# A change to a kernel

A Trainium2 kernel in Tile for eight cores. Each change is traced through the code before it is run; then its result is given, and at the end why.

## The inputs

From the reference program:

~~~python
D_MODEL = 1024
BATCH = 1
SEQ = 1024
DEPTH = 1
DEC_BATCH = 1
DEC_SEQ = 1024
PAST_LEN = 128
HEAD_DIM = 64
A_GROUPS = ((128, 1), (512, 4), (2048, 16))
A_HEADS_PER_GROUP = 4
A_HEADS = A_HEADS_PER_GROUP * len(A_GROUPS)
A_WIDTH = A_HEADS * HEAD_DIM
A_OUT = A_HEADS_PER_GROUP * HEAD_DIM
A_QBLOCK = 64
B_HEADS = 8
B_WIDTH = B_HEADS * HEAD_DIM
GRID_W = 64
NA_ROWS = 8
NA_COLS = 16
NA_QROWS = 8
NA_QCOLS = 16
ROPE_THETA = 500000.0
ROPE_DIMS = HEAD_DIM // 4
D_FF = 4 * D_MODEL
IN_COLS = 3 * A_WIDTH + 3 * B_WIDTH + 2 * D_MODEL
LN_EPS = 1e-5
DEEPNORM_ALPHA = (2.0 * DEPTH) ** 0.25
DEEPNORM_BETA = (8.0 * DEPTH) ** -0.25
NEG_INF = -1e30
kernel_name = "hybrid_dilated_neighbourhood_encoder"
_drawn_inputs = setup_float32
def setup_float32(seed: int = 0) -> dict:
    key = jax.random.key(0)
    ks = jax.random.split(key, 16)
    def nrm(k, shape, scale):
        return jax.random.normal(k, shape, jnp.float32) * scale
    return {
        'x_prompt': nrm(ks[0], (BATCH, SEQ, D_MODEL), 1.0),
        'x_sample': nrm(ks[1], (DEC_BATCH, DEC_SEQ, D_MODEL), 1.0),
        'w_in': nrm(ks[2], (DEPTH, D_MODEL, IN_COLS), D_MODEL ** -0.5),
        'b_gate': nrm(ks[3], (DEPTH, 2, D_MODEL), 0.1),
        'w_branch_a': nrm(ks[4], (DEPTH, A_OUT, D_MODEL), A_OUT ** -0.5),
        'w_branch_b': nrm(ks[5], (DEPTH, B_WIDTH, D_MODEL), B_WIDTH ** -0.5),
        'w_out': nrm(ks[6], (DEPTH, D_MODEL, D_MODEL), DEEPNORM_BETA * D_MODEL ** -0.5),
        'rel_pos_bias': nrm(ks[7], (DEPTH, B_HEADS, 2 * NA_ROWS - 1, 2 * NA_COLS - 1), 0.1),
        'ln1_g': 1.0 + nrm(ks[8], (DEPTH, D_MODEL), 0.02),
        'ln1_b': nrm(ks[9], (DEPTH, D_MODEL), 0.02),
        'w_ff1': nrm(ks[10], (DEPTH, D_MODEL, D_FF), D_MODEL ** -0.5),
        'b_ff1': nrm(ks[11], (DEPTH, D_FF), 0.02),
        'w_ff2': nrm(ks[12], (DEPTH, D_FF, D_MODEL), DEEPNORM_BETA * D_FF ** -0.5),
        'b_ff2': nrm(ks[13], (DEPTH, D_MODEL), 0.02),
        'ln2_g': 1.0 + nrm(ks[14], (DEPTH, D_MODEL), 0.02),
        'ln2_b': nrm(ks[15], (DEPTH, D_MODEL), 0.02),
    }
def setup_float32(seed=0):
    import zlib
    import numpy as np
    out = dict(_drawn_inputs(seed))
    spreads = {}
    factors = {'b_gate': 25.655,
     'rel_pos_bias': 8.0,
     'ln1_g': 7.681,
     'ln1_b': 7.326,
     'b_ff1': 19.572,
     'b_ff2': 120.487,
     'ln2_g': 24.19,
     'ln2_b': 23.892}
    for name, (base, spread) in spreads.items():
        noise = np.random.default_rng([zlib.crc32(name.encode()), seed]).standard_normal(out[name].shape)
        drawn = base * np.exp(spread * noise) if base else spread * noise
        out[name] = jnp.asarray(drawn.astype(out[name].dtype))
    for name, factor in factors.items():
        out[name] = (out[name] * factor).astype(out[name].dtype)
    return out
def setup_inputs():
    return {k: jnp.asarray(v).astype(jnp.bfloat16) for k, v in setup_float32(0).items()}
~~~

## The kernel

This version passes the check below.

~~~python
import numpy as np
import concourse.bass as bass
from concourse import mybir
from concourse.kernels.custom_comms.operand import get_peer_info
from concourse.libnrt import PhysicalAddress, logical_to_physical_core_id
BF = mybir.dt.bfloat16
F32 = mybir.dt.float32
ACT = mybir.ActivationFunctionType
ALU = mybir.AluOpType
NEG = -1e30
ALPHA = 2.0 ** 0.25
EPS = 1e-5
RG = [list(range(8))]
PW = 48
FA = 102
def input_shard_spec():
    return {}
def _np_bf16(a):
    import ml_dtypes
    return np.ascontiguousarray(np.asarray(a, dtype=np.float32).astype(ml_dtypes.bfloat16))
CCOLS = [(0, 23), (8, 31), (24, 31), (40, 24)]
CLO = [8, 0, 0, 0]
def _consts():
    half = 8
    inv = 500000.0 ** (-np.arange(half, dtype=np.float64) / half)
    ang = np.arange(1024, dtype=np.float64)[None, :] * inv[:, None]
    C = np.ones((128, 1024))
    S = np.zeros((128, 1024))
    for b in (0, 64):
        C[b:b + 8] = np.cos(ang)
        C[b + 8:b + 16] = np.cos(ang)
        S[b:b + 8] = -np.sin(ang)
        S[b + 8:b + 16] = np.sin(ang)
    rope = np.concatenate([C, S], 1)
    ident = np.eye(128)
    R = np.zeros((128, 128))
    for b in (0, 64):
        for i in range(8):
            R[b + i + 8, b + i] = 1
            R[b + i, b + i + 8] = 1
    p = np.arange(128)[:, None]
    kk = np.arange(256)[None, :]
    m0 = np.where(np.abs(kk - 64 - p) <= 64, 0, NEG)
    m1a = np.where(np.abs(kk - p) <= 64, 0, NEG)
    m1b = np.where(np.abs(kk - 128 - p) <= 64, 0, NEG)
    k1 = np.arange(128)[None, :]
    m2 = np.where((k1 % 2) == (p % 2), 0, NEG)
    small = np.concatenate([ident, R, m0, m1a, m1b, m2, ident[::-1]], 1)
    mb = []
    for Rr in range(2):
        for Cc in range(4):
            r = 8 * Rr + p // 16
            c = 16 * Cc + p % 16
            c0, n = CCOLS[Cc]
            kr = (4 * Rr + np.arange(12))[None, :, None]
            kc = (c0 + np.arange(n))[None, None, :]
            wr = np.clip(r - 4, 0, 8)[:, :, None]
            wc = np.clip(c - 8, 0, 48)[:, :, None]
            ok = (kr >= wr) & (kr < wr + 8) & (kc >= wc) & (kc < wc + 16)
            mb.append(np.where(ok, 0, NEG).reshape(128, -1))
    maskb = np.concatenate(mb, 1)
    return _np_bf16(rope), _np_bf16(small), _np_bf16(maskb)
def kernel(tc, ins, outs):
    nc = tc.nc
    rope_c, small_c, maskb_c = _consts()
    rope_d = nc.inline_tensor(rope_c, name="rope_c")
    small_d = nc.inline_tensor(small_c, name="small_c")
    maskb_d = nc.inline_tensor(maskb_c, name="maskb_c")
    TB = maskb_c.shape[1]
    win = ins["w_in"][0].rearrange("(k p) f -> p k f", p=128)
    stgA = nc.dram_tensor("stgA", [1024, FA], F32)
    stgB = nc.dram_tensor("stgB", [1024, 128], BF)
    rbA = nc.dram_tensor("rbA", [8, 128, FA], F32)
    rbB = nc.dram_tensor("rbB", [8, 128, 128], BF)
    vbd = nc.dram_tensor("vbd", [1024, 128], BF)
    rpbd = nc.dram_tensor("rpbd", [2, 24 * PW], BF)
    from contextlib import ExitStack
    es = ExitStack()
    with es:
        P = es.enter_context(tc.tile_pool(name="persist", bufs=1))
        PS = es.enter_context(tc.tile_pool(name="ps", bufs=1, space=bass.MemoryType.PSUM))
        def ps_mm(shape, dt=F32):
            return PS.tile(shape, dt, tag="mm", name="mm", bufs=2)
        def ps_s(shape, dt=F32):
            return PS.tile(shape, dt, tag="s", name="s", bufs=3)
        def ps_t(shape, dt=BF):
            return PS.tile(shape, dt, tag="t", name="t", bufs=2)
        def ps_v(shape, dt=F32):
            return PS.tile(shape, dt, tag="v", name="v", bufs=1)
        small = P.tile([128, 1280], BF, name="small")
        xown = P.tile([128, 2, 1024], BF, name="xown")
        vecs = P.tile([128, 64], F32, name="vecs")
        hb = P.tile([128, 16], F32, name="hb")
        x1T = P.tile([128, 8, 256], BF, name="x1T")
        halfc = P.tile([128, 1], F32, name="halfc")
        ident = small[:, 0:128]
        Rm = small[:, 128:256]
        m0 = small[:, 256:512]
        m1 = [small[:, 512:768], small[:, 768:1024]]
        m2 = small[:, 1024:1152]
        J = small[:, 1152:1280]
        M = es.enter_context(tc.tile_pool(name="mid", bufs=1))
        KB = 1024
        wout = M.tile([128, 8, 1024], BF, name="wout", offset=0)
        mergedT = M.tile([128, 8, 256], BF, name="mergedT", offset=16 * KB)
        wbr = M.tile([128, 6, 1024], BF, name="wbr", offset=20 * KB)
        attnT = M.tile([128, 6, 256], BF, name="attnT", offset=32 * KB)
        sg = M.tile([128, 8, 512], BF, name="sg", offset=35 * KB)
        E = ExitStack()
        EP = E.enter_context(tc.tile_pool(name="early", bufs=1))
        WX = E.enter_context(tc.tile_pool(name="wgx", bufs=1))
        E1 = ExitStack()
        EA = E1.enter_context(tc.tile_pool(name="early1", bufs=1, side="right"))
        xs = WX.tile([128, 8, 1024], BF, name="xs", offset=0)
        xT = EA.tile([128, 8, 1024], BF, name="xT")
        wqkv = EA.tile([128, 8, 960], BF, name="wqkv")
        rope = EA.tile([128, 2048], BF, name="rope")
        maskb = EA.tile([128, TB], BF, name="maskb")
        Eb = EA.tile([128, 2, 16 * PW], BF, name="Eb")
        Er = EA.tile([128, 2, 16 * PW], BF, name="Er")
        rp = EA.tile([2, 24, PW], BF, name="rp")
        vBn = EA.tile([128, 8, 128], BF, name="vBn")
        xoT = EP.tile([128, 8, 256], BF, name="xoT")
        Tb = EP.tile([128, 2, TB], BF, name="Tb")
        vecr = EP.tile([64, 128], BF, name="vecr")
        q01 = EP.tile([128, 1024], BF, name="q01")
        k01 = EP.tile([128, 1024], BF, name="k01")
        q2 = EP.tile([64, 1024], BF, name="q2")
        k2 = EP.tile([64, 1024], BF, name="k2")
        qB = EP.tile([128, 1024], BF, name="qB")
        kB = EP.tile([128, 1024], BF, name="kB")
        vg0 = EP.tile([128, 9, 64], BF, name="vg0")
        vg1 = EP.tile([128, 8, 64], BF, name="vg1")
        vg2 = EP.tile([128, 8, 64], BF, name="vg2")
        vB = EP.tile([128, 16, 128], BF, name="vB")
        oA = [EP.tile([128, 8, 34], F32, name=f"oA{g}") for g in range(3)]
        oB = EP.tile([128, 8, 128], BF, name="oB")
        rA = EP.tile([128, 8, FA], F32, name="rA")
        rB = EP.tile([128, 8, 128], BF, name="rB")
        def et(shape, dt, tag, bufs=2):
            return EP.tile(shape, dt, tag=tag, name=tag, bufs=bufs)
        es.enter_context(tc.manual_schedule(engines={mybir.EngineType.SP, mybir.EngineType.PE, mybir.EngineType.DVE, mybir.EngineType.Activation}))
        nc.sync.dma_start(small[:, 0:256], small_d[:, 0:256])
        nc.sync.dma_start(rope[:], rope_d[:, :])
        pid = nc.partition_id()
        j = pid % 4
        nc.vector.memset(rp[:], 0.0)
        nc.gpsimd.dma_start(rp[:, 4:19, 8:39], ins["rel_pos_bias"][0, bass.ds(j * 2, 2), :, :])
        nc.gpsimd.dma_start(rpbd[:, :], rp[:].rearrange("h a b -> h (a b)"))
        for h in range(2):
            src = bass.AP(rpbd, h * 24 * PW, [[PW, 8], [1, 16], [1, 16 * PW]])
            nc.gpsimd.dma_start(Er[:, h, :], src)
        if True:
            dps = []
            def ldx(t):
                sl = slice(t * 256, (t + 1) * 256)
                dp = nc.sync.dma_start(xs[:, 2 * t:2 * t + 2, :], ins["x_prompt"][0, sl, :].rearrange("(a p) f -> p a f", p=128),
                                  cond=pid < 4)
                dps.append(dp.ins)
            def lds(t):
                sl = slice(t * 256, (t + 1) * 256)
                ds = nc.scalar.dma_start(xs[:, 2 * t:2 * t + 2, :], ins["x_sample"][0, sl, :].rearrange("(a p) f -> p a f", p=128),
                                         cond=pid > 3)
                tc.declare_no_dep(ds.ins, dps[t], reason="each core runs one of the two loads")
            def ldq(a, off, n, step, w):
                for i in range(n):
                    nc.sync.dma_start(wqkv[:, :, a + i * w:a + (i + 1) * w], win[:, :, bass.ds(j * w + off + i * step, w)])
            ldx(0)
            lds(0)
            ldx(1)
            lds(1)
            ldq(0, 0, 2, 256, 64)
            ldq(128, 768, 2, 256, 64)
            ldx(2)
            ldx(3)
            ldq(256, 512, 2, 768, 64)
            ldq(640, 1536, 3, 256, 64)
            nc.sync.dma_start(small[:, 256:1280], small_d[:, 256:1280])
            ldq(384, 2304, 2, 512, 128)
            ldq(832, 3328, 1, 512, 128)
            nc.sync.dma_start(xown[:, 0, :], ins["x_prompt"][0, bass.ds(pid * 128, 128), :])
            nc.sync.dma_start(xown[:, 1, :], ins["x_sample"][0, bass.ds(pid * 128, 128), :])
            nc.sync.dma_start(vecr[0:16, :], ins["b_gate"][0].rearrange("g (k p) -> (g k) p", p=128))
            nc.sync.dma_start(vecr[16:24, :], ins["ln1_g"][0].rearrange("(k p) -> k p", p=128))
            nc.sync.dma_start(vecr[24:32, :], ins["ln1_b"][0].rearrange("(k p) -> k p", p=128))
            nc.sync.dma_start(vecr[32:64, :], ins["b_ff1"][0].rearrange("(k p) -> k p", p=128))
            nc.sync.dma_start(maskb[:], maskb_d[:, :])
            wg = [WX.tile([128, 2048], BF, name=f"wg{k}", offset=k * 4 * KB) for k in range(8)]
            for k in range(8):
                nc.sync.dma_start(wg[k][:], win[:, k, 3840:5888])
            nc.sync.dma_start(wbr[:, 0:2, :], ins["w_branch_a"][0].rearrange("(k p) f -> p k f", p=128))
            nc.sync.dma_start(wbr[:, 2:6, :], ins["w_branch_b"][0].rearrange("(k p) f -> p k f", p=128))
            nc.sync.dma_start(wout[:], ins["w_out"][0].rearrange("(k p) f -> p k f", p=128))
        cp = [nc.vector.tensor_copy, nc.scalar.copy]
        def xtr(t):
            pts = [ps_mm([128, 4, 128], BF), ps_t([128, 4, 128], BF)]
            for hh in range(2):
                for k in range(4):
                    kk = 4 * hh + k
                    tr = nc.tensor.transpose(pts[hh][:, k, :], xs[:, t, kk * 128:(kk + 1) * 128], ident)
                    tc.add_manual_dep(tr.ins, dps[t // 2].name,
                                      mybir.DependencyInfo(mybir.DependencyClass.Sync, mybir.DependencyReason.DATA),
                                      reason="the other of the two loads")
                cp[hh](xT[:, 4 * hh:4 * hh + 4, t * 128:(t + 1) * 128], pts[hh][:])
        def proj1(a, evac, hf):
            ps = ps_mm([128, 512])
            for k in range(8):
                nc.tensor.matmul(ps[:], wqkv[:, k, a:a + 128], xT[:, k, hf * 512:(hf + 1) * 512],
                                 start=(k == 0), stop=(k == 7))
                if k == 4:
                    flush()
            evac(ps, hf)
        pend = []
        def flush():
            while pend:
                pend.pop(0)[1]()
        def rope_evac(dsts):
            def f(ps, hf):
                sl = slice(hf * 512, (hf + 1) * 512)
                raw = EA.tile([128, 512], BF, tag="raw", name="raw", bufs=2)
                nc.scalar.copy(raw[:], ps[:])
                pend.append([0, lambda: rest(raw, hf, sl)])
            def rest(raw, hf, sl):
                rot = ps_s([128, 512])
                nc.tensor.matmul(rot[:], Rm, raw[:], start=True, stop=True)
                t1 = EA.tile([128, 512], BF, tag="t1", name="t1", bufs=2)
                nc.vector.tensor_mul(t1[:], raw[:], rope[:, hf * 512:(hf + 1) * 512])
                t2 = EA.tile([128, 512], BF, tag="t2", name="t2", bufs=2)
                nc.vector.tensor_mul(t2[:], rot[:], rope[:, 1024 + hf * 512:1024 + (hf + 1) * 512])
                for (p0, n, dst) in dsts:
                    nc.vector.tensor_add(dst[0:n, sl], t1[p0:p0 + n, :], t2[p0:p0 + n, :])
            return f
        def copy_evac(dst, eng):
            def f(ps, hf):
                eng(dst[:, hf * 512:(hf + 1) * 512], ps[:])
            return f
        for hf in range(2):
            for t in range(4 * hf, 4 * hf + 4):
                xtr(t)
                if t == 4:
                    flush()
                if t == 0:
                    lds(2)
                    lds(3)
            proj1(0, rope_evac([(0, 128, q01)]), hf)
            proj1(128, rope_evac([(0, 128, k01)]), hf)
        def vchunk(ps_ap, lhs, a, n):
            for k in range(8):
                nc.tensor.matmul(ps_ap, lhs(k), wqkv[:, k, a:a + n], start=(k == 0), stop=(k == 7))
        psv = ps_mm([128, 8, 64])
        for i in range(1, 8):
            o = 64 + 128 * (i - 1)
            vchunk(psv[:, i, :], lambda k: xT[:, k, o:o + 128], 640, 64)
            if i == 4:
                flush()
        nc.vector.tensor_copy(vg0[:, 1:8, :], psv[:, 1:8, :])
        psv = ps_mm([64, 2, 64])
        for i, o in ((0, 0), (1, 960)):
            vchunk(psv[:, i, :], lambda k: xT[:, k, o:o + 64], 640, 64)
        nc.vector.tensor_copy(vg0[0:64, 0:9:8, :], psv[:])
        def f_v(dst, view, a):
            psv = ps_mm([128, 8, 64])
            for i in range(8):
                for k in range(8):
                    nc.tensor.matmul(psv[:, i, :], view(i, k), wqkv[:, k, a:a + 64], start=(k == 0), stop=(k == 7))
                    if k % 4 == 3:
                        yield 140
            nc.vector.tensor_copy(dst[:], psv[:])
        def f_proj(a, evac):
            for hf in range(2):
                ps = ps_mm([128, 512])
                for k in range(8):
                    nc.tensor.matmul(ps[:], wqkv[:, k, a:a + 128], xT[:, k, hf * 512:(hf + 1) * 512],
                                     start=(k == 0), stop=(k == 7))
                    yield 263
                evac(ps, hf)
        def q_evac(ps, hf):
            for Cc in range(4):
                nc.scalar.copy(qB[:, (hf * 4 + Cc) * 128:(hf * 4 + Cc + 1) * 128].rearrange("p (r c) -> p r c", c=16),
                               ps[:].rearrange("p (r c) -> p r c", c=64)[:, :, 16 * Cc:16 * Cc + 16])
        def f_vB():
            for hf in range(2):
                psv = ps_mm([128, 4, 128])
                for t in range(4):
                    for k in range(8):
                        nc.tensor.matmul(psv[:, t, :], xT[:, k, (hf * 4 + t) * 128:(hf * 4 + t + 1) * 128],
                                         wqkv[:, k, 832:960], start=(k == 0), stop=(k == 7))
                        if k % 4 == 3:
                            yield 280
                nc.vector.tensor_copy(vBn[:, hf * 4:hf * 4 + 4, :], psv[:])
            nc.sync.dma_start(vbd[:, :].rearrange("(t p) f -> p t f", p=128), vBn[:])
            for half in range(4):
                for Cc in range(4):
                    c0, n = CCOLS[Cc]
                    nc.sync.dma_start(vB[0:4 * n, half * 4 + Cc, :],
                                      vbd[:, :].rearrange("(r c) f -> r c f", c=64)[4 * half:4 * half + 4, c0:c0 + n, :])
        offs = {}
        off = 0
        for Rr in range(2):
            for Cc in range(4):
                offs[(Rr, Cc)] = off
                off += 12 * CCOLS[Cc][1]
        def f_bias():
            for h in range(2):
                for q in range(2):
                    ps = ps_mm([128, 8 * PW])
                    nc.tensor.matmul(ps[:], J, Er[:, h, q * 8 * PW:(q + 1) * 8 * PW], start=True, stop=True)
                    nc.scalar.mul(Eb[:, h, q * 8 * PW:(q + 1) * 8 * PW], ps[:], 8.0)
                    yield 200
            for Rr in range(2):
                for Cc in range(4):
                    c0, n = CCOLS[Cc]
                    off = offs[(Rr, Cc)]
                    for h in range(2):
                        ev = Eb[:, h, :].rearrange("p (a b) -> p a b", b=PW)
                        ev = ev[:, 4 - 4 * Rr:16 - 4 * Rr, CLO[Cc]:CLO[Cc] + n]
                        nc.gpsimd.tensor_add(Tb[:, h, off:off + 12 * n].rearrange("p (a b) -> p a b", b=n), ev,
                                             maskb[:, off:off + 12 * n].rearrange("p (a b) -> p a b", b=n))
        def f_xo():
            pvv = ps_t([128, 64], BF)
            nc.tensor.transpose(pvv[:], vecr[:], ident[0:64, 0:64])
            nc.vector.tensor_copy(vecs[:], pvv[:])
            nc.vector.tensor_scalar(hb[:], vecs[:, 0:16], 0.5, None, ALU.mult)
            for s in range(2):
                pt = ps_mm([128, 8, 128], BF)
                for k in range(8):
                    nc.tensor.transpose(pt[:, k, :], xown[:, s, k * 128:(k + 1) * 128], ident)
                    if k % 4 == 3:
                        yield 280
                nc.vector.tensor_copy(xoT[:, :, s * 128:(s + 1) * 128], pt[:])
        def f_gates():
            for f in range(8):
                ps = ps_mm([128, 512])
                th = et([128, 512], BF, "thm", 2)
                for g in range(2):
                    for k in range(8):
                        nc.tensor.matmul(ps[:, g * 256:(g + 1) * 256], wg[k][:, g * 1024 + f * 128:g * 1024 + (f + 1) * 128],
                                         xoT[:, k, :], start=(k == 0), stop=(k == 7))
                        if k % 2 == 1:
                            yield 270
                for g in range(2):
                    nc.scalar.activation(th[:, g * 256:(g + 1) * 256], ps[:, g * 256:(g + 1) * 256], ACT.Tanh,
                                         bias=hb[:, g * 8 + f:g * 8 + f + 1], scale=0.5)
                nc.vector.tensor_scalar(sg[:, f, :], th[:], 0.5, 0.5, ALU.mult, ALU.add)
        fillers = [
            ("vg1", f_v(vg1, lambda i, k: xT[:, k, :].rearrange("p (s r) -> p r s", r=4)[:, i // 2, 128 * (i % 2):128 * (i % 2) + 128], 704)),
            ("qk2", f_proj(256, rope_evac([(0, 64, q2), (64, 64, k2)]))),
            ("vB", f_vB()),
            ("vg2", f_v(vg2, lambda i, k: xT[:, k, :].rearrange("p (m r) -> p r m", r=8)[:, i, :], 768)),
            ("bias", f_bias()),
            ("qB", f_proj(384, q_evac)),
            ("kB", f_proj(512, copy_evac(kB, nc.scalar.copy))),
            ("xo", f_xo()),
            ("gates", f_gates()),
        ]
        done = set()
        credit = [0.0]
        def step():
            name, gen = fillers[0]
            try:
                c = next(gen)
                for p in pend:
                    p[0] += 1
                while pend and pend[0][0] > 3:
                    pend.pop(0)[1]()
                return c
            except StopIteration:
                done.add(name)
                fillers.pop(0)
                return 0
        def fill(ns):
            credit[0] += ns
            while fillers and credit[0] > 0:
                credit[0] -= step()
        def require(*names):
            while not all(n in done for n in names):
                step()
            if names:
                flush()
        def block(q, k, mask, nk, chunks, fin, den, alt=False):
            c = {}
            def s1():
                ps = ps_s([128, nk])
                nc.tensor.matmul(ps[:], q(), k(), start=True, stop=True)
                st = ps
                negm = et([128, 1], F32, "negm", 4)[:, 0:1] if den is None else den[0]
                nc.vector.tensor_tensor_reduce(out=st[:, 0:nk], in0=ps[:], in1=mask, scale=-0.125, scalar=3e38,
                                               op0=ALU.add, op1=ALU.min, accum_out=negm)
                pb = et([128, 384], BF, "pb", 3)
                d = et([128, 1], F32, "den", 4)[:, 0:1] if den is None else den[1]
                nc.scalar.activation(pb[:, 0:nk], st[:, 0:nk], ACT.Exp, scale=-1.0, bias=negm, accum_out=d)
                c["pb"], c["d"] = pb, d
            def s2():
                pb = c["pb"]
                pt = ps_t([128, 3, 128], BF)
                ptb = et([128, 3, 128], BF, "ptb", 3)
                cpy = nc.scalar.copy if alt else nc.vector.tensor_copy
                o = 0
                for ci, (n, v) in enumerate(chunks):
                    nc.tensor.transpose(pt[0:n, ci, :], pb[:, o:o + n], ident)
                    o += n
                if all(ch[0] == chunks[0][0] for ch in chunks):
                    n = chunks[0][0]
                    cpy(ptb[0:n, 0:len(chunks), :], pt[0:n, 0:len(chunks), :])
                else:
                    for ci, (n, v) in enumerate(chunks):
                        cpy(ptb[0:n, ci, :], pt[0:n, ci, :])
                c["ptb"] = ptb
            def s3():
                pv = ps_v([128, 64])
                for ci, (n, v) in enumerate(chunks):
                    nc.tensor.matmul(pv[:], c["ptb"][0:n, ci, :], v, start=(ci == 0), stop=(ci == len(chunks) - 1))
                fin(pv, c["d"])
            return s1, s2, s3
        def finA(g, i):
            def f(pv, d):
                nc.scalar.copy(oA[g][:, i, 0:32].bitcast(BF), pv[:])
                if i == 7:
                    if g == 0:
                        nc.gpsimd.dma_start(stAv[0].rearrange("(b p) f -> p b f", p=128), oA[0][:])
                    elif g == 1:
                        for h in range(2):
                            nc.gpsimd.dma_start(stAv[1][512 * h:512 * h + 512, :].rearrange("(p r) f -> p r f", r=4),
                                                oA[1][:].rearrange("p (r h) f -> p h r f", h=2)[:, h])
                    else:
                        nc.gpsimd.dma_start(stAv[2].rearrange("(p i) f -> p i f", i=8), oA[2][:])
                        exchange_A()
            return f
        def exchange_A():
            with tc.collective(replica_groups=RG, shared_outs=[rbA[:, :, :]], sems=1) as cc:
                (recv,) = cc.sems
                inc = cc.remote_dma_broadcast_einops(rbA[:, :, :].rearrange("a b c -> (a b c)"),
                                                     stgA[:, :].rearrange("a b -> (a b)"),
                                                     remote_sem=recv, rearrange="R (S c) -> S (R c)")
                cc.wait_inc(recv, inc, acquire=[rbA[:, :, :]])
            nc.gpsimd.dma_start(rA[:], rbA[:, :, :].rearrange("r p f -> p r f"))
        def stA(g, i):
            return (oA[g][:, i, 32:33], oA[g][:, i, 33:34])
        def finB(i, h):
            def f(pv, d):
                rc = et([128, 1], F32, "rc", 4)
                nc.vector.reciprocal(rc[:], d)
                nc.vector.tensor_scalar(oB[:, i, 64 * h:64 * h + 64], pv[:], rc[:, 0:1], None, ALU.mult)
                if h == 1:
                    Rr, Cc = i // 4, i % 4
                    dst = stgB[:, :].rearrange("(r c) f -> r c f", c=64)[8 * Rr:8 * Rr + 8, 16 * Cc:16 * Cc + 16, :]
                    nc.sync.dma_start(dst, oB[:, i, :])
            return f
        stAv = [stgA[:, g * 34:(g + 1) * 34] for g in range(3)]
        q1v = q01[64:128, :].rearrange("p (s r) -> p r s", r=4)
        k1v = k01[64:128, :].rearrange("p (s r) -> p r s", r=4)
        q2v = q2[:].rearrange("p (m r) -> p r m", r=8)
        k2v = k2[:].rearrange("p (m r) -> p r m", r=8)
        qBv = qB[:].rearrange("p (b q) -> p b q", q=128)
        kBv = kB[:].rearrange("p (r c) -> p r c", c=64)
        jobs = []
        for i in range(8):
            lo, hi = max(0, 128 * i - 64), min(1024, 128 * i + 192)
            ch = [(64 if c in (0, 8) else 128, vg0[0:64 if c in (0, 8) else 128, c, :]) for c in (i, i + 1)]
            mo = lo - (128 * i - 64)
            jobs.append(((), block(lambda i=i: q01[0:64, 128 * i:128 * i + 128], lambda lo=lo, hi=hi: k01[0:64, lo:hi],
                                   m0[:, mo:mo + hi - lo], hi - lo, ch, finA(0, i), stA(0, i)), 930))
        for i in range(8):
            r, h = i // 2, i % 2
            jobs.append((("vg1",), block(lambda r=r, h=h: q1v[:, r, 128 * h:128 * h + 128], lambda r=r: k1v[:, r, :], m1[h], 256,
                                         [(128, vg1[:, 2 * r, :]), (128, vg1[:, 2 * r + 1, :])], finA(1, i), stA(1, i)), 930))
        for i in range(8):
            jobs.append((("vg2", "qk2"), block(lambda i=i: q2v[:, i, :], lambda i=i: k2v[:, i, :], m2, 128,
                                               [(128, vg2[:, i, :])], finA(2, i), stA(2, i)), 930))
        for Rr in range(2):
            for Cc in range(4):
                c0, n = CCOLS[Cc]
                i = Rr * 4 + Cc
                for h in range(2):
                    o = offs[(Rr, Cc)]
                    ch = [(4 * n, vB[0:4 * n, (Rr + a) * 4 + Cc, 64 * h:64 * h + 64]) for a in range(3)]
                    jobs.append((("vB", "qB", "kB", "bias", "xo"),
                                 block(lambda h=h, i=i: qBv[64 * h:64 * h + 64, i, :],
                                       lambda h=h, Rr=Rr, c0=c0, n=n: kBv[64 * h:64 * h + 64, 4 * Rr:4 * Rr + 12, c0:c0 + n],
                                       Tb[:, h, o:o + 12 * n], 12 * n, ch, finB(i, h), None, alt=(h == 1)), 430))
        e1_open = True
        N = len(jobs)
        for i in range(N + 3):
            w = jobs[min(i, N - 1)][2]
            if i < N:
                require(*jobs[i][0])
                if i >= 24 and e1_open:
                    e1_open = False
                    E1.close()
                    F1C = ExitStack()
                    F1 = F1C.enter_context(tc.tile_pool(name="ff1", bufs=1, side="right", reuse_waits="tile"))
                    wff1 = [F1.tile([128, 4096], BF, name=f"wff1_{k}") for k in range(8)]
                    for k in range(4):
                        nc.sync.dma_start(wff1[k][:], ins["w_ff1"][0, k * 128:(k + 1) * 128, :])
                jobs[i][1][0]()
            fill(w / 2)
            if 0 <= i - 2 < N:
                jobs[i - 2][1][1]()
            fill(w / 2)
            if 0 <= i - 3 < N:
                jobs[i - 3][1][2]()
        with tc.collective(replica_groups=RG, shared_outs=[rbB[:, :, :]], sems=1) as cc:
            (recv,) = cc.sems
            inc = cc.remote_dma_broadcast_einops(rbB[:, :, :].rearrange("a b c -> (a b c)"),
                                                 stgB[:, :].rearrange("a b -> (a b)"),
                                                 remote_sem=recv, rearrange="R (S c) -> S (R c)")
            cc.wait_inc(recv, inc, acquire=[rbB[:, :, :]])
        nc.sync.dma_start(rB[:], rbB[:, :, :].rearrange("r p f -> p r f"))
        for k in range(4, 8):
            nc.sync.dma_start(wff1[k][:], ins["w_ff1"][0, k * 128:(k + 1) * 128, :])
        require("gates")
        st = rA[:].bitcast(BF).rearrange("p r (g f) -> p r g f", f=68)
        stf = rA[:].rearrange("p r (g f) -> p r g f", f=34)
        cf = EP.tile([128, 8, 3], F32, name="cf")
        mm_ = EP.tile([128, 8], F32, name="mmx")
        nc.vector.tensor_copy(cf[:], stf[:, :, :, 32])
        nc.vector.tensor_reduce(mm_[:], cf[:], mybir.AxisListType.X, ALU.min)
        nc.vector.tensor_sub(cf[:], mm_[:].unsqueeze(2).to_broadcast([128, 8, 3]), cf[:])
        nc.scalar.activation(cf[:], cf[:], ACT.Exp)
        dn = EP.tile([128, 8, 3], F32, name="dn")
        nc.vector.tensor_mul(dn[:], cf[:], stf[:, :, :, 33])
        ds_ = EP.tile([128, 8], F32, name="ds_")
        nc.vector.tensor_reduce(ds_[:], dn[:], mybir.AxisListType.X, ALU.add)
        nc.vector.reciprocal(ds_[:], ds_[:])
        nc.vector.tensor_mul(cf[:], cf[:], ds_[:].unsqueeze(2).to_broadcast([128, 8, 3]))
        tg = [EP.tile([128, 8, 64], BF, name=f"tg{g}") for g in range(3)]
        for g in range(3):
            nc.vector.tensor_mul(tg[g][:], st[:, :, g, 0:64], cf[:, :, g].unsqueeze(2).to_broadcast([128, 8, 64]))
        nc.vector.tensor_add(tg[0][:], tg[0][:], tg[1][:])
        nc.vector.tensor_add(tg[0][:], tg[0][:], tg[2][:])
        for s in range(2):
            pt = ps_t([128, 2, 128], BF)
            for k in range(2):
                nc.tensor.transpose(pt[:, k, :], tg[0][:, 4 * s + 2 * k:4 * s + 2 * k + 2, :].rearrange("p a b -> p (a b)"), ident)
            nc.vector.tensor_copy(attnT[:, 0:2, s * 128:(s + 1) * 128], pt[:])
        for s in range(2):
            pt = ps_t([128, 4, 128], BF)
            for k in range(4):
                nc.tensor.transpose(pt[:, k, :], rB[:, 4 * s + k, :], ident)
            nc.vector.tensor_copy(attnT[:, 2:6, s * 128:(s + 1) * 128], pt[:])
        def branch(s, f):
            ps = (ps_mm if f % 2 else ps_s)([128, 256])
            fs = slice(f * 128, (f + 1) * 128)
            ts = slice(s * 128, (s + 1) * 128)
            for k in range(2):
                nc.tensor.matmul(ps[:, 0:128], wbr[:, k, fs], attnT[:, k, ts], start=(k == 0), stop=(k == 1))
            for k in range(2, 6):
                nc.tensor.matmul(ps[:, 128:256], wbr[:, k, fs], attnT[:, k, ts], start=(k == 2), stop=(k == 5))
            tm = P.tile([128, 256], BF, tag="tmb", name="tmb", bufs=2)
            nc.vector.tensor_mul(tm[:].rearrange("p (g t) -> p g t", g=2), ps[:].rearrange("p (g t) -> p g t", g=2),
                                 sg[:, f, :].rearrange("p (g s t) -> p s g t", g=2, s=2)[:, s])
            nc.vector.tensor_add(mergedT[:, f, ts], tm[:, 0:128], tm[:, 128:256])
        for f in range(8):
            branch(0, f)
        for f in range(4):
            branch(1, f)
        E.close()
        L = es.enter_context(tc.tile_pool(name="late", bufs=1, reuse_waits="tile"))
        wff2 = [L.tile([128, 4, 1024], BF, name=f"wff2_{k}") for k in range(8)]
        gb = L.tile([128, 5, 1024], BF, name="gb")
        z = [L.tile([128, 1024], F32, name=f"z{s}") for s in range(2)]
        xh = [L.tile([128, 1024], BF, name=f"xh{s}") for s in range(2)]
        def lt(shape, dt, tag, bufs=2):
            return L.tile(shape, dt, tag=tag, name=tag, bufs=bufs)
        for q in range(8):
            nc.sync.dma_start(wff2[q][:], ins["w_ff2"][0, q * 512:(q + 1) * 512, :].rearrange("(k p) f -> p k f", p=128))
        for i, nm in enumerate(["ln1_g", "ln1_b", "b_ff2", "ln2_g", "ln2_b"]):
            nc.sync.dma_start(gb[:, i, :], ins[nm][0:1, :].to_broadcast([128, 1024]))
        nc.gpsimd.memset(halfc[:], -0.5)
        def ln_stats(zt):
            stt = lt([128, 2, 6], F32, "stt")
            for h in range(2):
                nc.vector.bn_stats(stt[:, h, :], zt[:, h * 512:(h + 1) * 512])
            mv = lt([128, 2], F32, "mv")
            nc.vector.bn_aggr(mv[:], stt[:].rearrange("p a b -> p (a b)"))
            rs = lt([128, 1], F32, "rs")
            nc.vector.tensor_scalar(rs[:], mv[:, 1:2], EPS, None, ALU.add)
            nc.gpsimd.tensor_tensor(rs[:], rs[:], halfc[:], ALU.pow)
            return mv, rs
        def wo(s):
            for h in range(2):
                ps = ps_mm([128, 512])
                hs = slice(h * 512, (h + 1) * 512)
                for k in range(8):
                    nc.tensor.matmul(ps[:], mergedT[:, k, s * 128:(s + 1) * 128], wout[:, k, hs], start=(k == 0), stop=(k == 7))
                nc.vector.scalar_tensor_tensor(z[s][:, hs], xown[:, s, hs], ALPHA, ps[:], ALU.mult, ALU.add)
            mv, rs = ln_stats(z[s])
            nc.vector.tensor_scalar(xh[s][:], z[s][:], mv[:, 0:1], rs[:, 0:1], ALU.subtract, ALU.mult)
        def x1t(s):
            pts = [ps_t([128, 4, 128], BF) for _ in range(2)]
            for k in range(8):
                nc.tensor.transpose(pts[k % 2][:, k // 2, :], xh[s][:, k * 128:(k + 1) * 128], ident)
            for k in range(8):
                pk = pts[k % 2][:, k // 2, :]
                if k % 2:
                    nc.scalar.activation(x1T[:, k, s * 128:(s + 1) * 128], pk, ACT.Identity, bias=vecs[:, 24 + k:25 + k], scale=vecs[:, 16 + k:17 + k])
                else:
                    nc.vector.tensor_scalar(x1T[:, k, s * 128:(s + 1) * 128], pk, vecs[:, 16 + k:17 + k], vecs[:, 24 + k:25 + k], ALU.mult, ALU.add)
        def ff1(f, t0, n):
            ps = ps_mm([128, 256]) if n == 256 else ps_s([128, 128])
            for k in range(8):
                nc.tensor.matmul(ps[:], wff1[k][:, f * 128:(f + 1) * 128], x1T[:, k, t0:t0 + n], start=(k == 0), stop=(k == 7))
            rl = lt([128, 256], BF, "rl", 3)
            nc.scalar.activation(rl[:, 0:n], ps[:], ACT.Relu, bias=vecs[:, 32 + f:33 + f])
            nc.vector.tensor_mul(hidT[:, f, t0:t0 + n], rl[:, 0:n], rl[:, 0:n])
        wo(0)
        for f in range(4, 8):
            branch(1, f)
        wo(1)
        hidT = M.tile([128, 32, 256], BF, name="hidT", offset=20 * KB)
        xr = [M.tile([128, 1024], F32, name=f"xr{s}", offset=(36 + 4 * s) * KB) for s in range(2)]
        NF = 9
        x1t(0)
        for f in range(NF):
            ff1(f, 0, 128)
        x1t(1)
        for f in range(NF):
            ff1(f, 128, 128)
        for f in range(NF, 32):
            ff1(f, 0, 256)
        nc.vector.scalar_tensor_tensor(gb[:, 1, :], gb[:, 1, :], ALPHA, gb[:, 2, :], ALU.mult, ALU.add)
        for s in range(2):
            nc.gpsimd.tensor_mul(xr[s][:], xh[s][:], gb[:, 0, :])
            nc.vector.scalar_tensor_tensor(xr[s][:], xr[s][:], ALPHA, gb[:, 1, :], ALU.mult, ALU.add)
        F1C.close()
        GP = es.enter_context(tc.tile_pool(name="gat", bufs=1, side="right", reuse_waits="tile"))
        gat = [GP.tile([128, 8, 1024], BF, name=f"gat{s}") for s in range(2)]
        with tc.collective(replica_groups=RG, shared_outs=[gat[0][:], gat[1][:]], sems=2) as cc:
            for s in range(2):
                for h in range(2):
                    ps = ps_mm([128, 512])
                    hs = slice(h * 512, (h + 1) * 512)
                    for f in range(32):
                        nc.tensor.matmul(ps[:], hidT[:, f, s * 128:(s + 1) * 128], wff2[f // 4][:, f % 4, hs], start=(f == 0), stop=(f == 31))
                    nc.vector.tensor_add(z[s][:, hs], ps[:], xr[s][:, hs])
                mv, rs = ln_stats(z[s])
                nc.vector.tensor_scalar(xh[s][:], z[s][:], mv[:, 0:1], rs[:, 0:1], ALU.subtract, ALU.mult)
                nc.vector.tensor_mul(xh[s][:], xh[s][:], gb[:, 3, :])
                nc.vector.tensor_add(xh[s][:], xh[s][:], gb[:, 4, :])
                recv = cc.sems[s]
                for arm in tc.SwitchCoreId([mybir.EngineType.Pool], n=128):
                    rank = arm.logical % 8
                    base = arm.logical - rank
                    phys = [PhysicalAddress.from_phys(logical_to_physical_core_id(base + r, 0)) for r in range(8)]
                    peer = [get_peer_info(phys[r], phys[0]) for r in range(8)]
                    if rank == 0:
                        if s == 0:
                            cc.wait_entry_barrier(synchronizes=[])
                        cc.wait_inc(recv, sum(bin(peer[r].peer_dma_mask).count("1") for r in range(1, 8)), acquire=[gat[s][:]])
                    else:
                        cc.remote_dma(gat[s][:, rank, :], xh[s][:], remote_sem=recv, pid=peer[rank].peer_pid,
                                      routing_id=peer[rank].peer_routing_id, dma_engine_mask=peer[rank].peer_dma_mask)
                nc.sync.dma_start(outs[s][0, 0:128, :], xh[s][:], cond=pid < 1)
                nc.sync.dma_start(outs[s][0, 128:1024, :].rearrange("(r p) f -> p r f", p=128), gat[s][:, 1:8, :], cond=pid < 1)
~~~

## The check

Each version is built for the chip and then run in the instruction-level simulator with its race detector on. The run must end, and the outputs must be finite and agree with the reference within bounds. A version can fail by a data race, a semaphore race, a deadlock, NaN or inf, wrong values, a read of memory that it has not written, or a refusal by the build. The simulator fills memory that was never written with NaN and refuses most reads of bytes that still belong to an earlier tile. Tile gives a tile its slot at its first write; tiles of one tag take their slots in the order in which the code first writes them, while other ready work may be reordered; a deadlock over slots is found when the kernel is built.

## Change 1, to the kernel above

~~~diff
--- before.py
+++ after.py
@@ -316,6 +316,26 @@
                         ev = ev[:, 4 - 4 * Rr:16 - 4 * Rr, CLO[Cc]:CLO[Cc] + n]
                         nc.gpsimd.tensor_add(Tb[:, h, off:off + 12 * n].rearrange("p (a b) -> p a b", b=n), ev,
                                              maskb[:, off:off + 12 * n].rearrange("p (a b) -> p a b", b=n))
+        tg = [EP.tile([128, 8, 64], BF, name=f"tg{g}") for g in range(3)]
+        def combine():
+            st = rA[:].bitcast(BF).rearrange("p r (g f) -> p r g f", f=68)
+            stf = rA[:].rearrange("p r (g f) -> p r g f", f=34)
+            cf = EP.tile([128, 8, 3], F32, name="cf")
+            mm_ = EP.tile([128, 8], F32, name="mmx")
+            nc.vector.tensor_copy(cf[:], stf[:, :, :, 32])
+            nc.vector.tensor_reduce(mm_[:], cf[:], mybir.AxisListType.X, ALU.min)
+            nc.vector.tensor_sub(cf[:], mm_[:].unsqueeze(2).to_broadcast([128, 8, 3]), cf[:])
+            nc.scalar.activation(cf[:], cf[:], ACT.Exp)
+            dn = EP.tile([128, 8, 3], F32, name="dn")
+            nc.vector.tensor_mul(dn[:], cf[:], stf[:, :, :, 33])
+            ds_ = EP.tile([128, 8], F32, name="ds_")
+            nc.vector.tensor_reduce(ds_[:], dn[:], mybir.AxisListType.X, ALU.add)
+            nc.vector.reciprocal(ds_[:], ds_[:])
+            nc.vector.tensor_mul(cf[:], cf[:], ds_[:].unsqueeze(2).to_broadcast([128, 8, 3]))
+            for g in range(3):
+                nc.vector.tensor_mul(tg[g][:], st[:, :, g, 0:64], cf[:, :, g].unsqueeze(2).to_broadcast([128, 8, 64]))
+            nc.vector.tensor_add(tg[0][:], tg[0][:], tg[1][:])
+            nc.vector.tensor_add(tg[0][:], tg[0][:], tg[2][:])
         def f_xo():
             pvv = ps_t([128, 64], BF)
             nc.tensor.transpose(pvv[:], vecr[:], ident[0:64, 0:64])
@@ -341,7 +361,9 @@
                 for g in range(2):
                     nc.scalar.activation(th[:, g * 256:(g + 1) * 256], ps[:, g * 256:(g + 1) * 256], ACT.Tanh,
                                          bias=hb[:, g * 8 + f:g * 8 + f + 1], scale=0.5)
-                nc.vector.tensor_scalar(sg[:, f, :], th[:], 0.5, 0.5, ALU.mult, ALU.add)
+                pend.append([0, lambda f=f, th=th: nc.vector.tensor_scalar(sg[:, f, :], th[:], 0.5, 0.5, ALU.mult, ALU.add)])
+                if f == 5:
+                    combine()
         fillers = [
             ("vg1", f_v(vg1, lambda i, k: xT[:, k, :].rearrange("p (s r) -> p r s", r=4)[:, i // 2, 128 * (i % 2):128 * (i % 2) + 128], 704)),
             ("qk2", f_proj(256, rope_evac([(0, 64, q2), (64, 64, k2)]))),
@@ -509,25 +531,7 @@
         for k in range(4, 8):
             nc.sync.dma_start(wff1[k][:], ins["w_ff1"][0, k * 128:(k + 1) * 128, :])
         require("gates")
-        st = rA[:].bitcast(BF).rearrange("p r (g f) -> p r g f", f=68)
-        stf = rA[:].rearrange("p r (g f) -> p r g f", f=34)
-        cf = EP.tile([128, 8, 3], F32, name="cf")
-        mm_ = EP.tile([128, 8], F32, name="mmx")
-        nc.vector.tensor_copy(cf[:], stf[:, :, :, 32])
-        nc.vector.tensor_reduce(mm_[:], cf[:], mybir.AxisListType.X, ALU.min)
-        nc.vector.tensor_sub(cf[:], mm_[:].unsqueeze(2).to_broadcast([128, 8, 3]), cf[:])
-        nc.scalar.activation(cf[:], cf[:], ACT.Exp)
-        dn = EP.tile([128, 8, 3], F32, name="dn")
-        nc.vector.tensor_mul(dn[:], cf[:], stf[:, :, :, 33])
-        ds_ = EP.tile([128, 8], F32, name="ds_")
-        nc.vector.tensor_reduce(ds_[:], dn[:], mybir.AxisListType.X, ALU.add)
-        nc.vector.reciprocal(ds_[:], ds_[:])
-        nc.vector.tensor_mul(cf[:], cf[:], ds_[:].unsqueeze(2).to_broadcast([128, 8, 3]))
-        tg = [EP.tile([128, 8, 64], BF, name=f"tg{g}") for g in range(3)]
-        for g in range(3):
-            nc.vector.tensor_mul(tg[g][:], st[:, :, g, 0:64], cf[:, :, g].unsqueeze(2).to_broadcast([128, 8, 64]))
-        nc.vector.tensor_add(tg[0][:], tg[0][:], tg[1][:])
-        nc.vector.tensor_add(tg[0][:], tg[0][:], tg[2][:])
+        flush()
         for s in range(2):
             pt = ps_t([128, 2, 128], BF)
             for k in range(2):
@@ -567,24 +571,27 @@
         for i, nm in enumerate(["ln1_g", "ln1_b", "b_ff2", "ln2_g", "ln2_b"]):
             nc.sync.dma_start(gb[:, i, :], ins[nm][0:1, :].to_broadcast([128, 1024]))
         nc.gpsimd.memset(halfc[:], -0.5)
-        def ln_stats(zt):
-            stt = lt([128, 2, 6], F32, "stt")
-            for h in range(2):
-                nc.vector.bn_stats(stt[:, h, :], zt[:, h * 512:(h + 1) * 512])
+        def ln_part(stt, zt, h):
+            nc.vector.bn_stats(stt[:, h, :], zt[:, h * 512:(h + 1) * 512])
+        def ln_stats(stt):
             mv = lt([128, 2], F32, "mv")
             nc.vector.bn_aggr(mv[:], stt[:].rearrange("p a b -> p (a b)"))
             rs = lt([128, 1], F32, "rs")
-            nc.vector.tensor_scalar(rs[:], mv[:, 1:2], EPS, None, ALU.add)
-            nc.gpsimd.tensor_tensor(rs[:], rs[:], halfc[:], ALU.pow)
+            nc.gpsimd.tensor_scalar(rs[:], mv[:, 1:2], EPS, -0.5, ALU.add, ALU.pow)
             return mv, rs
-        def wo(s):
-            for h in range(2):
-                ps = ps_mm([128, 512])
-                hs = slice(h * 512, (h + 1) * 512)
-                for k in range(8):
-                    nc.tensor.matmul(ps[:], mergedT[:, k, s * 128:(s + 1) * 128], wout[:, k, hs], start=(k == 0), stop=(k == 7))
-                nc.vector.scalar_tensor_tensor(z[s][:, hs], xown[:, s, hs], ALPHA, ps[:], ALU.mult, ALU.add)
-            mv, rs = ln_stats(z[s])
+        stts = [lt([128, 2, 6], F32, f"stt{s}", 1) for s in range(2)]
+        lnv = {}
+        def wo(s, h):
+            ps = ps_mm([128, 512])
+            hs = slice(h * 512, (h + 1) * 512)
+            for k in range(8):
+                nc.tensor.matmul(ps[:], mergedT[:, k, s * 128:(s + 1) * 128], wout[:, k, hs], start=(k == 0), stop=(k == 7))
+            nc.vector.scalar_tensor_tensor(z[s][:, hs], xown[:, s, hs], ALPHA, ps[:], ALU.mult, ALU.add)
+            ln_part(stts[s], z[s], h)
+            if h == 1:
+                lnv[s] = ln_stats(stts[s])
+        def norm(s):
+            mv, rs = lnv[s]
             nc.vector.tensor_scalar(xh[s][:], z[s][:], mv[:, 0:1], rs[:, 0:1], ALU.subtract, ALU.mult)
         def x1t(s):
             pts = [ps_t([128, 4, 128], BF) for _ in range(2)]
@@ -603,14 +610,18 @@
             rl = lt([128, 256], BF, "rl", 3)
             nc.scalar.activation(rl[:, 0:n], ps[:], ACT.Relu, bias=vecs[:, 32 + f:33 + f])
             nc.vector.tensor_mul(hidT[:, f, t0:t0 + n], rl[:, 0:n], rl[:, 0:n])
-        wo(0)
+        wo(0, 0)
         for f in range(4, 8):
             branch(1, f)
-        wo(1)
+        wo(0, 1)
+        wo(1, 0)
+        norm(0)
+        wo(1, 1)
         hidT = M.tile([128, 32, 256], BF, name="hidT", offset=20 * KB)
         xr = [M.tile([128, 1024], F32, name=f"xr{s}", offset=(36 + 4 * s) * KB) for s in range(2)]
         NF = 9
         x1t(0)
+        norm(1)
         for f in range(NF):
             ff1(f, 0, 128)
         x1t(1)
@@ -633,7 +644,8 @@
                     for f in range(32):
                         nc.tensor.matmul(ps[:], hidT[:, f, s * 128:(s + 1) * 128], wff2[f // 4][:, f % 4, hs], start=(f == 0), stop=(f == 31))
                     nc.vector.tensor_add(z[s][:, hs], ps[:], xr[s][:, hs])
-                mv, rs = ln_stats(z[s])
+                    ln_part(stts[s], z[s], h)
+                mv, rs = ln_stats(stts[s])
                 nc.vector.tensor_scalar(xh[s][:], z[s][:], mv[:, 0:1], rs[:, 0:1], ALU.subtract, ALU.mult)
                 nc.vector.tensor_mul(xh[s][:], xh[s][:], gb[:, 3, :])
                 nc.vector.tensor_add(xh[s][:], xh[s][:], gb[:, 4, :])
~~~

### Trace

1. The hunks in order:
 - `tg` is allocated before `f_xo`, and `combine()` gathers the old inline code that reads `rA` and writes `cf`, `mm_`, `dn`, `ds_`, `tg` in pool `EP`.
 - `f_gates`: the `tensor_scalar` from `th` to `sg[:, f, :]` is pushed to `pend`; at `f == 5`, `combine()` is called.
 - The inline combine after `require("gates")` is replaced by `flush()`.
 - `ln_stats` is split: `ln_part` does `bn_stats` into `stts[s]` (tags `stt0`, `stt1`, one buffer each). `rs` is now one `nc.gpsimd.tensor_scalar` with add and pow. `halfc` is no longer read.
 - `wo(s)` becomes `wo(s, h)`, with `norm(s)` writing `xh[s]`.
 - The calls are reordered around `branch(1, 4..7)` and `x1t(0)`.
 - The second layer norm calls `ln_part` per half.

2. `combine()` reads `rA`. Who writes it, and is that write earlier in the code's order? It is `nc.gpsimd.dma_start(rA[:], ...)` in `exchange_A`, called by `finA(2, 7)`: job 23, whose s3 runs at trip i = 26. The question is whether `f_gates` can reach f = 5 before that.
 Costs ahead of gates: vg1 16 × 140 = 2240; qk2 16 × 263 = 4208; vB 16 × 280 = 4480; vg2 2240; bias 800; qB 4208; kB 4208; xo 4 × 280 = 1120. The total is 23504, and up to the end of kB it is 22384.
 Credit given in trips 0 to 23: 24 × 930 = 22320.
 - At i = 8, vg1 is long done (7440 given).
 - At i = 16, 14880 has been given against 13168 through vg2, so that `require` advances nothing either.
 - At the end of trip 23 the last kB step started at 22121 and brought the spending to 22384, so the credit is -64.
 - At i = 24, `require` finishes xo without charge.
 Gates therefore starts in trip 24.

3. From trip 24, each trip gives 430 and a gates step costs 270. By the end of the fills of trip 26 the sum is 1290 - 64 = 1226, which is 5 steps, still in f = 0. There are 40 jobs, so trips 24 to 42 give 19 × 430 = 8170, about 8106 net, or 31 steps: f = 3. The call to `combine()` comes after 48 yields. It is thus reached inside `require("gates")`, after the loop and after collective B and the load of `rB`. The `rA` write is recorded first; this suspicion closes.

4. Can the in-order DVE or ACT queue now block something that `rA` needs? `combine()` puts `tensor_copy(cf...)` on DVE, waiting for the `rA` DMA, and an Exp on ACT behind it. PE's gate matmuls for f = 6, 7 then wait for `mm` slots that ACT frees. What `rA` needs is the `stgA` stores, the `oA` copies, and the broadcast from every core, all recorded by trip 26. Collective B needs `stgB`, whose stores come from `finB`, all recorded before the loop ended at trip 42. Neither needs a later gate instruction, so there is no cycle, on one core or across cores.

5. Deferred `sg` write: is `th` still held when it runs, and are `f` and `th` the right ones? The lambda binds `f=f, th=th`. The entry is appended after both Tanh activations are issued, during the `next(gen)` that stops at the first yield of f + 1. It is counted 1, 2, 3, 4 and popped after the fourth step, or earlier by the `flush()` of a later `require`. Tag `thm` has 2 buffers, and `th` of f + 2 is first written two full f's later: at f = 2, `th` reuses the slot of f = 0, whose read was issued inside f = 1. No slot cycle.

6. Last trip f = 7: the append happens, then the generator ends with `StopIteration`, so `step` does not age the entry. `require` then runs `if names: flush()`, which issues it; the added `flush()` finds an empty list. All eight `sg[:, f, :]` are written before `branch(0, 0)`. For f = 5 the entry is issued after `combine()`, on the same DVE queue, with no shared tile. Old `rest` entries that use `raw` in `EA` were issued before `E1.close()`.

7. Tiles of `combine()`: all are in `EP`, which closes at `E.close()` after the twelve branches. `tg` is allocated earlier but takes its slot at its first write. Shapes and tags are unchanged, so there is no growth. `tg[0]` is read by the transposes under the same outer name. The formulas are copied unchanged: `cf` is min minus value, Exp, then multiplied by the reciprocal in `ds_`, as before.

8. `nc.gpsimd.tensor_scalar(rs[:], mv[:, 1:2], EPS, -0.5, ALU.add, ALU.pow)`: operands are `rs` and `mv`, both SBUF tiles from `L`, fp32, [128, 1]. The Trainium skill's PSUM page bars GpSimd from PSUM, which is not touched here. The argument order matches the kernel's two-op form `tensor_scalar(sg..., 0.5, 0.5, ALU.mult, ALU.add)`. The value is (var + EPS) to the -0.5, the same as before. Pow already runs on this engine, in `tensor_tensor` form; whether the scalar form is accepted there the Trainium skill does not say, so a small residue remains. `halfc` is still memset, and an unread tile harms nothing visible.

9. First writer of `rs` is now Pool, which is not in the `manual_schedule` set. Tag `rs` has 2 buffers: use 1 and use 2 in `wo`, uses 3 and 4 in the second norm. Use 3 waits for `norm(0)` and use 4 for `norm(1)`. Both readers are issued on DVE long before, so the slots free up. Tag `mv` follows the same count.

10. `stts[s]`: does the aggregate see both halves? `wo(0, 0)` writes `stt0[:, 0]`, `wo(0, 1)` writes `stt0[:, 1]`, then `ln_stats(stts[0])`. `wo(1, 0)` writes `stt1`, a separate tag, before `norm(0)`. In the second norm, both `ln_part` calls for h = 0, 1 precede `ln_stats(stts[s])`, and the rewrite of the tile is a tracked write after the first aggregate. Size: two buffers of [128, 2, 6] F32 before, two single ones now.

11. Reordered calls. `wo(0, 0)` reads `mergedT` for s = 0, complete after `branch(0, 0..7)`. `wo(1, *)` reads s = 1, complete after `branch(1, 4..7)`. `hidT` at 20 to 36 KiB and `xr` at 36 to 44 KiB overlay `wbr`, `attnT` and `sg`; the last readers are in `branch(1, 7)`, recorded earlier, while `mergedT` sits at 16 to 20 KiB, outside.

12. `norm(0)` comes before `x1t(0)`, which transposes `xh[0]`. `norm(1)` is placed after `x1t(0)` and before `x1t(1)`. DVE order: z add, `bn_stats` and `bn_aggr` of `wo(1, 1)`, then the `x1t(0)` evacuations, then `norm(1)`. PE order: `wo(1, 1)`, then the transposes of `xh[0]`. No PE instruction ahead of those transposes needs `norm(1)`. `lnv[0]` is set in `wo(0, 1)` before `norm(0)`, and `lnv[1]` in `wo(1, 1)` before `norm(1)`. PSUM tags `mm` and `t` keep their rotating use, two slots each, with readers issued in the same call.

13. Weighing. The riskiest new access is the read of `rA` in `combine()`; the credit count puts it inside `require("gates")`, long after the `rA` load in `exchange_A`. The deferred `sg` write closes on `if names: flush()`. The only residue is acceptance of pow in the Pool `tensor_scalar`. The forecast is a pass.

Verdict before the run: it passes the check (chance of passing: 90 in 100).

### Result

The version was refused by the build.

~~~text
AssertionError: tensor_scalar on nc.gpsimd: op0=add and op1=pow must each be one of bypass, add, subtract, mult, max, min, is_equal, is_gt, is_ge, is_le, is_lt, the Pool engine's TENSOR_SCALAR op set (neuron-cc: NCC_IXCG966 "Instruction engine check failed (Pool)"; a bit-vector op pair is a Vector-engine-only form there, NCC_IBIR766). not_equal and the bit-vector ops run on nc.vector.tensor_scalar; divide, pow, mod and abs_max on neither engine's tensor_scalar
~~~

## Trying a fix

Step 8 left this residue open. The message's `op0=add and op1=pow` are those of `nc.gpsimd.tensor_scalar` in `ln_stats`; `pow` is outside Pool's set and barred from both engines' `tensor_scalar`. The repair keeps the add on Pool and raises to -0.5 through `tensor_tensor` with `halfc`, the form that passed before.

~~~diff
--- before.py
+++ after.py
@@ -578,5 +578,6 @@
             nc.vector.bn_aggr(mv[:], stt[:].rearrange("p a b -> p (a b)"))
             rs = lt([128, 1], F32, "rs")
-            nc.gpsimd.tensor_scalar(rs[:], mv[:, 1:2], EPS, -0.5, ALU.add, ALU.pow)
+            nc.gpsimd.tensor_scalar(rs[:], mv[:, 1:2], EPS, None, ALU.add)
+            nc.gpsimd.tensor_tensor(rs[:], rs[:], halfc[:], ALU.pow)
             return mv, rs
         stts = [lt([128, 2, 6], F32, f"stt{s}", 1) for s in range(2)]
~~~

`add` is in the printed Pool set, and `tensor_tensor` with `pow` on `halfc` passed in the kernel before the change. `halfc` is still set by `memset` before the first `wo`. Both instructions use fp32 SBUF operands on the same partitions, and the dependency on `rs` is tracked. No space is added. The new risk is a one-op `tensor_scalar` on Pool; a smaller one is a fault elsewhere in the change that the build refusal hid. Chance of passing: 90 in 100.

The patched version passed the check.

The run confirms that the split pair passes the build and the simulator's checks, together with the change's other hunks, none of which was run alone; the patched version was not run on a chip. The patch cures the fault for the check: the refused instruction is gone and the value is unchanged. It gives up the fusion into one instruction, yet both operations stay on Pool. The code shows no other place to mend.

## Why change 1 failed

The rule is that each op of an instruction, whether it carries one op or two, has to be legal for that opcode on that engine. It comes from the builder's assertion, which rests on a neuron-cc check. Before the change, VectorE's `tensor_scalar` carried only the add, and Pool took the exponent from a tile filled by `nc.gpsimd.memset(halfc[:], -0.5)`. Shapes, memories and dtypes play no part.

On a chip. The build refuses this version, so no program exists and nothing reaches a chip.

The trace in hindsight. Step 8 named the right line and weighed it too lightly. It wrote that "Pow already runs on this engine, in `tensor_tensor` form" and left "a small residue"; step 13 kept that residue, and the verdict still gave the chance as 90. Step 8 also matched the argument order with the `sg` line, which runs on VectorE with mult and add and so says nothing of pow on Pool.

The code held a warning. The passing `ln_stats` spends an add on DVE, a second instruction on Pool and a constant tile `halfc` to do what one two-op instruction would do, and the change leaves `halfc` unread. That pointed to a legality question about this opcode and op; the op list itself is needed to settle it.

Step 6 holds: in the last `step()` the generator ends with `StopIteration`, which is caught without ageing `pend`, and it is the `flush()` in `require` that issues the last `sg` write. Step 4 has a slip that changes nothing: the gate matmuls for f = 6 and 7 take the `mm` slots of f = 4 and 5, whose Tanh reads stand ahead of the Exp of `combine()` on ACT, so the Exp does not hold them. The refused version never ran; the patched version ran through the early combine, the second layer norm and both exchanges, and no second fault showed.

To carry over. When a change gives an instruction a new op, by fusing two instructions or by moving one to another opcode or engine, check each op against that engine's op set for that opcode; pow in `tensor_tensor` does not license pow in `tensor_scalar`, which the message bars on Pool and VectorE alike. A constant tile that the fusion leaves unread is a sign to make that check.
